# A change to a kernel

A Trainium2 kernel in raw Bass for eight cores. Each change is traced through the code before it is run; then its result is given, and at the end why.

## The inputs

From the reference program:

~~~python
D_MODEL = 1024
BATCH = 8
SEQ = 2048
DEPTH = 2
N_MIXERS = 2
SB_HEADS = 16
SB_HEAD_DIM = D_MODEL // SB_HEADS
Q_BLOCK = 128
D_RNN = (D_MODEL * 5) // 4
LRU_BLOCKS = 10
LRU_BLOCK_W = D_RNN // LRU_BLOCKS
CONV_W = 4
LRU_C = 8.0
D_FF = ((8 * D_MODEL // 3 + 127) // 128) * 128
N_SUB = 3
MACARON_W = 0.5
EPS = 1e-6
N_SB_LAYERS = (DEPTH + 1) // 2
N_LRU_LAYERS = DEPTH // 2
def setup_inputs(seed: int = 0) -> dict:
    key = jax.random.key(seed)
    ks = jax.random.split(key, 24)
    D = D_MODEL
    f32 = jnp.float32
    nrm = lambda k, shape, s: jax.random.normal(k, shape, f32) * s
    x = nrm(ks[0], (BATCH, SEQ, D), 1.0)
    c = nrm(ks[1], (BATCH, D), 1.0)
    mod_w = nrm(ks[2], (DEPTH, D, N_SUB * 3 * D), 0.2 * D ** -0.5)
    mod_b = nrm(ks[3], (DEPTH, N_SUB * 3 * D), 0.05)
    norm_g = 1.0 + nrm(ks[4], (DEPTH, N_SUB, D), 0.02)
    ffn_w_gu = nrm(ks[5], (DEPTH, 2, D, 2 * D_FF), D ** -0.5)
    ffn_w_down = nrm(ks[6], (DEPTH, 2, D_FF, D), D_FF ** -0.5)
    sb_w_qkv = nrm(ks[7], (N_SB_LAYERS, D, 3 * D), D ** -0.5)
    sb_w_o = nrm(ks[8], (N_SB_LAYERS, D, D), D ** -0.5)
    lru_w_in = nrm(ks[9], (N_LRU_LAYERS, D, 2 * D_RNN), D ** -0.5)
    lru_conv_w = nrm(ks[10], (N_LRU_LAYERS, CONV_W, D_RNN), CONV_W ** -0.5)
    lru_conv_b = nrm(ks[11], (N_LRU_LAYERS, D_RNN), 0.02)
    lru_w_r = nrm(ks[12], (N_LRU_LAYERS, LRU_BLOCKS, LRU_BLOCK_W, LRU_BLOCK_W), LRU_BLOCK_W ** -0.5)
    lru_b_r = nrm(ks[13], (N_LRU_LAYERS, D_RNN), 0.1)
    lru_w_i = nrm(ks[14], (N_LRU_LAYERS, LRU_BLOCKS, LRU_BLOCK_W, LRU_BLOCK_W), LRU_BLOCK_W ** -0.5)
    lru_b_i = nrm(ks[15], (N_LRU_LAYERS, D_RNN), 0.1)
    a_c = jax.random.uniform(ks[16], (N_LRU_LAYERS, D_RNN), f32, 0.9, 0.999)
    a0 = a_c ** (1.0 / LRU_C)
    lru_lambda = jnp.log(a0) - jnp.log1p(-a0)
    lru_w_out = nrm(ks[17], (N_LRU_LAYERS, D_RNN, D), D_RNN ** -0.5)
    final_norm_g = 1.0 + nrm(ks[18], (D,), 0.02)
    return {"x": x, "c": c, "mod_w": mod_w, "mod_b": mod_b, "norm_g": norm_g,
            "ffn_w_gu": ffn_w_gu, "ffn_w_down": ffn_w_down,
            "sb_w_qkv": sb_w_qkv, "sb_w_o": sb_w_o,
            "lru_w_in": lru_w_in, "lru_conv_w": lru_conv_w, "lru_conv_b": lru_conv_b,
            "lru_w_r": lru_w_r, "lru_b_r": lru_b_r, "lru_w_i": lru_w_i, "lru_b_i": lru_b_i,
            "lru_lambda": lru_lambda, "lru_w_out": lru_w_out, "final_norm_g": final_norm_g}
~~~

## The kernel

This version passes the check below. Parts that the changes do not touch are left out, as marked.

~~~python
import contextlib
import numpy as np
import concourse.bass as bass
import concourse.mybir as mybir
from concourse.bass_utils import run_bass_kernel_spmd
F32 = mybir.dt.float32
BF16 = mybir.dt.bfloat16
AF = mybir.ActivationFunctionType
ALU = mybir.AluOpType
EPS = 1e-6
LRU_C = 8.0
S, D, DFF, DRNN, DEPTH = 2048, 1024, 2816, 1280, 2
KD, NT, NB, KF, KR = D // 128, S // 512, S // 128, DFF // 128, DRNN // 128
NU = 18
GROUPS = ((0, 8), (8, 8), (16, 6))
NSLOT, SLOT = 3, 4096
TH = S // 2
O_C = 0
O_MODB = KD
O_G = O_MODB + DEPTH * 9 * KD
O_FG = O_G + DEPTH * 3 * KD
O_CW = O_FG + KD
O_CB = O_CW + KR * 4
O_BR = O_CB + KR
O_BI = O_BR + KR
O_LAM = O_BI + KR
NSM = O_LAM + KR
NCONST = 4 * 128
class Sig:
    def __init__(self, nc, name, known):
        self.sem = nc.alloc_semaphore(name=name)
        self.name = name
        self.n = 0
        self.at = {}
        self.known = known
    def mark(self, key, step=1):
        self.n += step
        self.at[key] = self.n
        return step
    def value(self, key):
        if self.known is None:
            return 1
        return self.known[self.name][key]
class Line:
    def __init__(self, h):
        self.h = h
        self.seen = {}
    def wait_ge(self, sig, key):
        v = sig.value(key)
        if v > self.seen.get(sig.name, 0):
            self.seen[sig.name] = v
            self.h.wait_ge(sig.sem, v)
def host_consts():
    j = np.arange(128)[:, None]
    s = np.arange(128)[None, :]
    ones = np.ones((128, 128), np.float32)
    negUI = -(j >= s).astype(np.float32)
    negLs = -(j < s).astype(np.float32)
    tri = (j < s).astype(np.float32)
    return np.ascontiguousarray(np.concatenate([ones, negUI, negLs, tri], axis=1))
def colmajor(v):
    v = np.asarray(v, np.float32).reshape(-1, 128)
    return np.ascontiguousarray(v.T)
def host_smalls(b, inputs):
    sm = np.zeros((128, NSM), np.float32)
    sm[:, O_C:O_C + KD] = colmajor(inputs["c"][b])
    for l in range(DEPTH):
        sm[:, O_MODB + l * 9 * KD: O_MODB + (l + 1) * 9 * KD] = colmajor(inputs["mod_b"][l])
        sm[:, O_G + l * 3 * KD: O_G + (l + 1) * 3 * KD] = colmajor(inputs["norm_g"][l].reshape(-1))
    sm[:, O_FG:O_FG + KD] = colmajor(inputs["final_norm_g"])
    cw = np.asarray(inputs["lru_conv_w"][0], np.float32)
    sm[:, O_CW:O_CW + KR * 4] = cw.T.reshape(KR, 128, 4).transpose(1, 0, 2).reshape(128, KR * 4)
    for o, nm in ((O_CB, "lru_conv_b"), (O_BR, "lru_b_r"), (O_BI, "lru_b_i"), (O_LAM, "lru_lambda")):
        sm[:, o:o + KR] = colmajor(inputs[nm][0])
    return sm
def downs(g):
    return [(0, 512), (512, 512)] if g == len(GROUPS) - 1 else [(o, 256) for o in range(0, D, 256)]
def mod_pumps():
    at = {("norm", 0, 0): [(0, u) for u in range(4)]}
    todo = [(0, u) for u in range(4, NU)]
    for g, (g0, gn) in enumerate(GROUPS):
        for pu in range(gn // 2):
            at["pu", 0, 0, g, pu] = [todo.pop(0)] if todo else []
        for du in range(len(downs(g))):
            at["du", 0, 0, g, du] = [todo.pop(0)] if todo and g < 2 else []
    assert not todo
    return at
PUMPS = mod_pumps()
LRU_ITS = [(half, ug) for half in range(2) for ug in range(KR // 2)]
NEXT = {(0, 0): (0, 1), (0, 1): (0, 2), (0, 2): (1, 0), (1, 0): (1, 1), (1, 1): (1, 2), (1, 2): (2, 0)}
LO_PARTS = (range(0, 6), range(6, KR))
LO_AT = {3: (0, 0, 0), 4: (0, 0, 1), 5: (0, 1, 0), 6: (0, 1, 1), 8: (1, 0, 0), 9: (1, 0, 1)}
def lo_groups(og):
    return [(o, t) for o in range(4 * og, 4 * og + 4) for t in range(2)]
def keyblocks(qc):
    return list(range(4 * qc + 3, -1, -1))
def first_col(qc, kb):
    return max(0, 128 * (kb - 4 * qc))
STEPS = [(hg, hp, qc, kb) for hg in range(4) for hp in range(2) for qc in range(NT) for kb in keyblocks(qc)]
FIRST = {}
for _i, (_hg, _hp, _qc, _kb) in enumerate(STEPS):
    FIRST.setdefault((_hg, _hp, _qc), _i)
LAST = {(hg, hp, qc): FIRST[hg, hp, qc] + 4 * qc + 3 for hg, hp, qc in FIRST}
def side_jobs():
    jobs = []
    mods = [(1, u) for u in range(NU)]
    def qk(hg, hp, t):
        for kind in ("q", "k"):
            jobs.append(((kind, hg, hp, t), ("qk", hg, hp), 2, 4, FIRST[hg, 0, 0] if hp else FIRST.get((hg - 1, 1, 0), -1),
                         FIRST[hg, hp, t] - 4))
    def v(hg, tb):
        jobs.append((("v", hg, tb), ("v", hg), 1, 4, FIRST[hg - 1, 0, 0] + 2 if hg else -1, FIRST[hg, 0, tb // 4] + 1 - tb % 4))
    def wo(hg, t, first, due):
        for o in range(KD):
            jobs.append((("wo", hg, o, t), ("wo", hg), 1, 2, first, due))
    def mod(n):
        for _ in range(n):
            l, u = mods.pop(0)
            jobs.append((("mod", l, u), ("mod", l, u), 2, 3, 0, len(STEPS) - 2))
# ... lines 120 to 138 left out
def side_plan(jobs):
# ... lines 140 to 144 left out
    for i in range(-1, len(STEPS)):
# ... lines 146 to 148 left out
        while todo and (late >= 0 or (credit >= todo[0][3] and todo[0][4] <= i)):
            n, p, parts, cost, first, due = todo.pop(0)
            assert first <= i
            at[i].append((n, p, p == parts - 1))
            credit = max(credit - cost, -6)
            late -= 1
    assert not todo
    return at
JOBS = side_jobs()
SIDE = side_plan(JOBS)
JOB_NO = {job[0]: n for n, job in enumerate(JOBS)}
JOB_OUT = {"q": "qkv_set", "k": "qkv_set", "v": "qkv_set", "wo": "x_set", "mod": "mod_add"}
def weight_units(T):
    gu = [T["ffn_w_gu"][l, f].rearrange("(k p) c -> p k c", p=128) for l in range(2) for f in range(2)]
    qkv = T["sb_w_qkv"][0].rearrange("(k p) c -> p k c", p=128)
    win = T["lru_w_in"][0].rearrange("(k p) c -> p k c", p=128)
    units = []
    def mods(place):
        for l, u in PUMPS.get(place, []):
            src = T["mod_w"][l].rearrange("(k p) c -> p k c", p=128)[:, :, u * 512:(u + 1) * 512]
            units.append((("mod", l, u), [(src, 0, KD, 512)], "mod_mm", (l, u)))
    def ffn(l, f):
        for g, (g0, gn) in enumerate(GROUPS):
            for pu in range(gn // 2):
                c0 = (g0 + 2 * pu) * 128
                wgu = gu[l * 2 + f]
                units.append((("gu", l, f, g, pu),
                              [(wgu[:, :, c0:c0 + 256], 0, KD, 256),
                               (wgu[:, :, DFF + c0:DFF + c0 + 256], KD * 256, KD, 256)],
                              "up_mm", (l, f, g0 + 2 * pu + 1, NT - 1)))
                mods(("pu", l, f, g, pu))
            wd = T["ffn_w_down"][l, f][g0 * 128:(g0 + gn) * 128, :].rearrange("(k p) c -> p k c", p=128)
            for du, (c0, cn) in enumerate(downs(g)):
                units.append((("down", l, f, g, du), [(wd[:, :, c0:c0 + cn], 0, gn, cn)],
                              "down_mm", (l, f, g, (c0 + cn) // 128 - 1, NT - 1)))
                mods(("du", l, f, g, du))
    mods(("norm", 0, 0))
    ffn(0, 0)
    for job, unit, parts, cost, first, due in JOBS:
        if units[-1][0] == unit or units[-2][0] == unit:
            continue
        if unit[0] == "qk":
            c0 = (2 * unit[1] + unit[2]) * 128
            units.append((unit, [(qkv[:, :, c0:c0 + 128], 0, KD, 128), (qkv[:, :, D + c0:D + c0 + 128], KD * 128, KD, 128)],
                          "side_mm", ("k", unit[1], unit[2], NT - 1)))
        elif unit[0] == "v":
            c0 = 2 * D + unit[1] * 256
            units.append((unit, [(qkv[:, :, c0:c0 + 256], 0, KD, 256)], "side_mm", ("v", unit[1], NB - 1)))
        elif unit[0] == "wo":
            wo = T["sb_w_o"][0][unit[1] * 256:unit[1] * 256 + 256, :].rearrange("(k p) c -> p k c", p=128)
            units.append((unit, [(wo, 0, 2, D)], "side_mm" if unit[1] < 3 else "wo_mm", ("wo", unit[1], KD - 1, NT - 1)))
        else:
            src = T["mod_w"][unit[1]].rearrange("(k p) c -> p k c", p=128)[:, :, unit[2] * 512:(unit[2] + 1) * 512]
# ... lines 202 to 206 left out
    def lo(half, part, og):
        ks = LO_PARTS[part]
        src = T["lru_w_out"][0][ks[0] * 128:(ks[-1] + 1) * 128, og * 512:og * 512 + 512].rearrange("(k p) c -> p k c", p=128)
        units.append((("lo", half, part, og), [(src, 0, len(ks), 512)], "lo_mm", (half, part, 4 * og + 3, 1)))
    def win_unit(kind, i, c0):
        units.append(((kind, i), [(win[:, :, c0:c0 + 256], 0, KD, 256)], kind + "_mm", (i, 1)))
    win_unit("xb", 0, DRNN)
# ... lines 214 to 224 left out
SIGS = ("consts_in", "cbf_in", "x_in0", "x_in1", "x_in2", "x_in3", "w_in0", "w_in1", "w_in2", "out0", "out1",
# ... lines 226 to 234 left out
def build_once(known):
    nc = bass.Bass("TRN2", target_bir_lowering=False)
    T = {}
    for name, shape in (("x", [D, S]), ("smalls", [128, NSM]), ("consts", [128, NCONST]),
# ... lines 239 to 242 left out
        T[name] = nc.dram_tensor(name, shape, F32, kind="ExternalInput").ap()
    out_ap = nc.dram_tensor("out", [D, S], F32, kind="ExternalOutput").ap()
    sig = {n: Sig(nc, n, known) for n in SIGS}
    def sb(name, shape, dt):
        return nc.alloc_sbuf_tensor(name, list(shape), dt)
    xT = sb("xT", [128, KD, S], F32)
    hT = sb("hT", [128, KD, S], BF16)
# ... lines 250 to 267 left out
    pairs = [nc.alloc_psum_tensor(f"bank{i}", [128, 2, 512], F32) for i in range(4)]
    banks = [pairs[i // 2][:, i % 2, :] for i in range(8)]
    def scratch(*tiles):
        with contextlib.ExitStack() as stack:
            return [stack.enter_context(nc.sbuf_tensor(n, list(shape), dt)) for n, shape, dt in tiles]
    actT, sg0, sg1, onT0, onT1 = scratch(
        ("actT", [128, 8, S], BF16), ("sg0", [128, 512], F32), ("sg1", [128, 512], F32),
        ("onT0", [128, KD, 512], F32), ("onT1", [128, KD, 512], F32))
    onT = [onT0, onT1]
    sgs = [sg0, sg1]
# ... lines 278 to 289 left out
    units = weight_units(T)
    slot_of = {u[0]: i % NSLOT for i, u in enumerate(units)}
    def wview(unit, off, a, b):
        return wslots[slot_of[unit]][:, off:off + a * b].rearrange("p (a b) -> p a b", a=a)
    def cols(t):
        return slice(t * 512, (t + 1) * 512)
    def x_final(l, sub, t):
        return {(0, 0): ("x", t), (0, 1): ("f", 0, 0, 2, KD - 1, t), (0, 2): ("wo", 3, KD - 1, t),
                (1, 0): ("f", 0, 1, 2, KD - 1, t), (1, 1): ("f", 1, 0, 2, KD - 1, t),
                (1, 2): ("lo", t // 2, 1, KD - 1, t % 2), (2, 0): ("f", 1, 1, 2, KD - 1, t)}[l, sub]
    PHASES = ((0, 0), (0, 1), (0, 2), (1, 0), (1, 1), (1, 2))
    def tensor_engine(h):
        q = Line(h)
        def mm(out, lhsT, rhs, first, final, skip=False):
            return h.matmul(out, lhsT=lhsT, rhs=rhs, start=first, stop=final, skip_group_check=skip)
        def wait_unit(unit):
            q.wait_ge(sig[f"w_in{slot_of[unit]}"], unit)
        def mod_unit(l, u, b, before):
            wait_unit(("mod", l, u))
            if before is not None:
                q.wait_ge(*before)
            wv = wview(("mod", l, u), 0, KD, 512)
            for fl in range(4):
                for k in range(KD):
                    ins = mm(banks[b][:, fl:fl + 1], wv[:, k, fl * 128:(fl + 1) * 128], cact[:, k:k + 1], k == 0, k == KD - 1)
            ins.then_inc(sig["mod_mm"].sem, sig["mod_mm"].mark((l, u)))
        def pump(place, b, before):
            for l, u in PUMPS.get(place, []):
                mod_unit(l, u, b, before)
                before = (sig["mod_add"], (l, u))
        def norm_sum(l, sub, t):
            q.wait_ge(sig["sq_set"], (l, sub, t))
            if t > 0:
                q.wait_ge(sig["inv_set"], (l, sub, t - 1))
            for k in range(KD):
                ins = mm(banks[7][:], ones_bf, sq[:, k, :], k == 0, k == KD - 1)
            ins.then_inc(sig["norm_mm"].sem, sig["norm_mm"].mark((l, sub, t)))
        def first_norm():
            q.wait_ge(sig["cbf_in"], 0)
            norm_sum(0, 0, 0)
            q.wait_ge(sig["cact_set"], 0)
            pump(("norm", 0, 0), 6, None)
            for t in range(1, NT):
                norm_sum(0, 0, t)
        def ffn(l, f):
            sub = 2 * f
            nl, nsub = NEXT[l, sub]
            n = 0
            nd = 0
            pumped = (sig["mod_add"], (0, 3))
            for g, (g0, gn) in enumerate(GROUPS):
                for pu in range(gn // 2):
                    unit = ("gu", l, f, g, pu)
                    wait_unit(unit)
                    wg, wu = wview(unit, 0, KD, 256), wview(unit, KD * 256, KD, 256)
                    for cc in range(2):
                        fa = g0 + 2 * pu + cc
                        for t in range(NT):
                            r = n % 2
                            q.wait_ge(sig["h_set"], (l, sub, t))
                            if n >= 2:
                                q.wait_ge(sig["silu_set"], (l, f, n - 2))
                            for k in range(KD):
                                ins = mm(banks[r][:], wg[:, k, cc * 128:(cc + 1) * 128], hT[:, k, cols(t)], k == 0, k == KD - 1)
                            ins.then_inc(sig["gate_up_mm"].sem, sig["gate_up_mm"].mark((l, f, fa, t)))
                            if n >= 2:
                                q.wait_ge(sig["act_set"], (l, f, n - 2))
                            for k in range(KD):
                                ins = mm(banks[2 + r][:], wu[:, k, cc * 128:(cc + 1) * 128], hT[:, k, cols(t)], k == 0, k == KD - 1)
                            ins.then_inc(sig["up_mm"].sem, sig["up_mm"].mark((l, f, fa, t)))
                            n += 1
                    pump(("pu", l, f, g, pu), 6, pumped)
                    if PUMPS.get(("pu", l, f, g, pu)):
                        pumped = (sig["mod_add"], PUMPS["pu", l, f, g, pu][-1])
                for du, (c0, cn) in enumerate(downs(g)[:4 if g < 2 else 0]):
                    unit = ("down", l, f, g, du)
                    wait_unit(unit)
                    for o in (2 * du, 2 * du + 1):
                        for t in range(NT):
                            down(l, f, g, unit, c0, cn, o, t, nd)
                            nd += 1
                    pump(("du", l, f, g, du), 6, pumped)
                    if PUMPS.get(("du", l, f, g, du)):
                        pumped = (sig["mod_add"], PUMPS["du", l, f, g, du][-1])
            for t in range(NT):
                for o in range(KD):
                    du = o // 4
                    unit = ("down", l, f, 2, du)
                    wait_unit(unit)
                    down(l, f, 2, unit, *downs(2)[du], o, t, nd)
                    nd += 1
                    if o == 3 and t > 0:
                        norm_sum(nl, nsub, t - 1)
            norm_sum(nl, nsub, NT - 1)
        def down(l, f, g, unit, c0, cn, o, t, nd):
            g0, gn = GROUPS[g]
            wd = wview(unit, 0, gn, cn)
            if nd >= 2:
                q.wait_ge(sig["x_set"], ("n", l, f, nd - 2))
            q.wait_ge(sig["act_set"], (l, f, (g0 + gn - 1) * NT + t))
            for k in range(gn):
                ins = mm(banks[4 + nd % 2][:], wd[:, k, o * 128 - c0:(o + 1) * 128 - c0], actT[:, k, cols(t)], k == 0, k == gn - 1)
            ins.then_inc(sig["down_mm"].sem, sig["down_mm"].mark((l, f, g, o, t)))
        def side(i):
            for n, p, done in SIDE[i]:
                job, unit, parts = JOBS[n][:3]
                kind = job[0]
                bank = banks[4 + n % 3]
                if p == 0:
                    wait_unit(unit)
                    if n >= 3:
                        before = JOBS[n - 3][0]
                        q.wait_ge(sig[JOB_OUT[before[0]]], before[1:] if before[0] == "mod" else before)
                if kind in ("q", "k"):
                    hg, hp, t = job[1:]
                    q.wait_ge(sig["h_set"], (0, 1, t))
                    wqk = wview(unit, 0 if kind == "q" else KD * 128, KD, 128)
                    for k in range(4 * p, 4 * p + 4):
                        ins = mm(bank, wqk[:, k, :], hT[:, k, cols(t)], k == 0, k == KD - 1)
                elif kind == "v":
                    hg, tb = job[1:]
                    q.wait_ge(sig["h_set"], (0, 1, tb // 4))
                    wv = wview(unit, 0, KD, 256)
                    for k in range(KD):
# ... lines 414 to 425 left out
                if done and kind == "mod":
                    ins.then_inc(sig["mod_mm"].sem, sig["mod_mm"].mark(job[1:]))
                elif done:
                    ins.then_inc(sig["side_mm"].sem, sig["side_mm"].mark(job))
        def attention():
            def z_mm(i):
# ... lines 432 to 437 left out
                for s in range(2):
                    pr = slice(64 * s, 64 * s + 64)
                    ins = mm(banks[s][:, c:512], kT[pr, hp, kb * 128:(kb + 1) * 128],
                             qT[pr, hp, qc * 512 + c:qc * 512 + 512], True, True)
                ins.then_inc(sig["z_mm"].sem, sig["z_mm"].mark(i))
            def r_mm(i, m, part):
                hg, hp, qc, kb = STEPS[i]
                c = first_col(qc, kb)
                for s in range(2):
                    ins = mm(banks[2 + s][:, c:512], m, sp_sb[i % 2][:, s, c:512], False, True, skip=True)
                ins.then_inc(sig["r_mm"].sem, sig["r_mm"].mark((i, part)))
            def r_zero():
                for s in range(2):
                    mm(banks[2 + s], zeros_bf[:, :], hT[:, 0, 0:512], True, True)
            def o_mm(i):
# ... lines 453 to 462 left out
                for s in range(2):
                    ins = mm(banks[7][64 * s:64 * s + 64, c:512], vv[hg % 2][:, kb, hp * 128 + s * 64:hp * 128 + s * 64 + 64],
                             w_sb[i % 2][:, s, c:512], False, True, skip=True)
                ins.then_inc(sig["o_mm"].sem, sig["o_mm"].mark(i))
            last = len(STEPS) - 1
            q.wait_ge(sig["zeros_set"], 0)
# ... lines 469 to 490 left out
            for o in range(KD):
                if o >= 4:
                    q.wait_ge(sig["x_set"], ("wo", 3, o - 4, NT - 1))
                for k in range(2):
                    ins = mm(banks[o % 4], wo[:, k, o * 128:(o + 1) * 128], oT[:, k, cols(NT - 1)], k == 0, k == 1)
                ins.then_inc(sig["wo_mm"].sem, sig["wo_mm"].mark(("wo", 3, o, NT - 1)))
            for t in range(NT):
                norm_sum(0, 2, t)
        def lru():
            last = len(LRU_ITS) - 1
            def xbranch(i, c, ts):
# ... lines 502 to 506 left out
                for t in ts:
                    q.wait_ge(sig["h_set"], (1, 1, 2 * half + t))
                    for k in range(KD):
                        ins = mm(banks[t], wx[:, k, c * 128:(c + 1) * 128], hT[:, k, cols(2 * half + t)], k == 0, k == KD - 1)
                if ts[-1] == 1:
                    ins.then_inc(sig["xb_mm"].sem, sig["xb_mm"].mark((i, c)))
            def gates_ri(i, c, t):
                n_ = 2 * LRU_ITS[i][1] + c
                q.wait_ge(sig["xcb_set"], (i, c))
                for j in range(2):
# ... lines 517 to 526 left out
                    ins = mm(banks[6 + j], wri[:, w0:w0 + 128], xcb[c][:, cols(t)], True, True)
                    ins.then_inc(sig["ri_mm"].sem, sig["ri_mm"].mark((i, c, t, j)))
            def gate(i, c):
                half, ug = LRU_ITS[i]
# ... lines 531 to 534 left out
                for t in range(2):
                    q.wait_ge(sig["h_set"], (1, 1, 2 * half + t))
                    for k in range(KD):
                        ins = mm(banks[2 + 2 * c + t], wga[:, k, c * 128:(c + 1) * 128], hT[:, k, cols(2 * half + t)], k == 0, k == KD - 1)
                ins.then_inc(sig["gate_mm"].sem, sig["gate_mm"].mark((i, c)))
            def out_group(half, part, o, t, bank):
                unit = ("lo", half, part, o // 4)
# ... lines 542 to 545 left out
                for n, k in enumerate(ks):
                    ins = mm(bank, wo[:, n, o % 4 * 128:o % 4 * 128 + 128], yT[:, k, cols(t)], n == 0, n == len(ks) - 1)
                ins.then_inc(sig["lo_mm"].sem, sig["lo_mm"].mark((half, part, o, t)))
            def out_proj(i, which):
                half, part, og = LO_AT[i]
# ... lines 551 to 601 left out
    def scalar_engine(h):
        q = Line(h)
        def act(out, in_, func, name, key, **kw):
            h.activation(out=out, in_=in_, func=func, **kw).then_inc(sig[name].sem, sig[name].mark(key))
        def square(l, sub, t):
            final = x_final(l, sub, t)
            if final[0] == "x":
                q.wait_ge(sig[f"x_in{t}"], t)
            else:
                q.wait_ge(sig["x_set"], final)
            if t > 0:
                q.wait_ge(sig["norm_mm"], (l, sub, t - 1))
            act(sq[:], xT[:, :, cols(t)], AF.Square, "sq_set", (l, sub, t))
        def shifted(l, sub, t, ks):
            q.wait_ge(sig["mod_fin"], (l, sub))
            for k in ks:
                q.wait_ge(sig["ntmp_set"], (l, sub, t, k))
                c = sub * 3 * KD + k
                act(hT[:, k, cols(t)], ntmp[k % 2][:], AF.Identity, "h_set", (l, sub, t) if k == KD - 1 else (l, sub, t, k),
                    bias=modv[l][:, c:c + 1], scale=1.0)
        def inv_root(l, sub, t):
            q.wait_ge(sig["norm_mm"], (l, sub, t))
            act(banks[7][:], banks[7][:], AF.Ln, "log_set", (l, sub, t), bias=float(D * EPS), scale=1.0)
            q.wait_ge(sig["log_set"], (l, sub, t))
            if t >= 2:
                q.wait_ge(sig["ntmp_set" if l < 2 else "on_set"], (l, sub, t - 2, KD - 1) if l < 2 else (t - 2, KD - 1))
            act(inv[t % 2][:], banks[7][:], AF.Exp, "inv_set", (l, sub, t), scale=-0.5)
        def norm(l, sub, ts):
            for t in ts:
                if t > ts[0]:
                    inv_root(l, sub, t - 1)
                    if l < 2:
                        shifted(l, sub, t - 1, range(0, 4))
                square(l, sub, t)
                if t > ts[0] and l < 2:
                    shifted(l, sub, t - 1, range(4, KD))
            inv_root(l, sub, ts[-1])
            if l < 2:
                shifted(l, sub, ts[-1], range(KD))
        def ffn(l, f):
            for n in range(KF * NT):
                q.wait_ge(sig["gate_up_mm"], (l, f, n // NT, n % NT))
                if n >= 2:
                    q.wait_ge(sig["act_set"], (l, f, n - 2))
                act(sgs[n % 2][:], banks[n % 2][:], AF.Silu, "silu_set", (l, f, n))
            norm(*NEXT[l, 2 * f], range(NT))
        def attention():
            def e_op(i):
                c = first_col(*STEPS[i][2:])
                q.wait_ge(sig["z_mm"], i)
                if i >= 3:
                    q.wait_ge(sig["w_set"], i - 3)
                act(e_sb[i % 3][:, :, c:512], pairs[0][:, :, c:512], AF.Exp, "e_set", i, scale=0.125)
            def sp_op(i):
                qc, kb = STEPS[i][2:]
                c = first_col(qc, kb)
                if kb >= 4 * qc:
                    q.wait_ge(sig["tri_set"], i)
                else:
                    q.wait_ge(sig["e_set"], i)
                if i >= 2:
                    q.wait_ge(sig["r_mm"], (i - 2, "local" if i - 2 == LAST[STEPS[i - 2][:3]] else "rest"))
                act(sp_sb[i % 2][:, :, c:512], e_sb[i % 3][:, :, c:512], AF.Ln, "sp_set", i, bias=1.0, scale=1.0)
            def E_op(i):
                c = first_col(*STEPS[i][2:])
                q.wait_ge(sig["r_mm"], (i, "local"))
                if i >= 2:
                    q.wait_ge(sig["w_set"], i - 2)
                act(E_sb[i % 2][:, :, c:512], pairs[1][:, :, c:512], AF.Exp, "E_set", i)
            e_op(0)
            sp_op(0)
            for i in range(len(STEPS)):
                if i + 1 < len(STEPS):
                    e_op(i + 1)
                E_op(i)
                if i + 1 < len(STEPS):
                    sp_op(i + 1)
            norm(0, 2, range(NT))
        def lru():
            last = len(LRU_ITS) - 1
            def xbranch(i, c):
                half, ug = LRU_ITS[i]
                q.wait_ge(sig["xb_mm"], (i, c))
                if half == 0:
                    act(halo[:, 2 * ug + c, :], banks[1][:, 508:512], AF.Copy, "halo_set", (i, c))
                if i > 0:
                    q.wait_ge(sig["conv_set"], (i - 1, c, 3))
                act(xbp[c][:, 4:4 + TH].rearrange("p (a b) -> p a b", a=2), pairs[0][:, :, :], AF.Copy, "xb_set", (i, c))
            def cast(i, c):
                q.wait_ge(sig["conv_set"], (i, c, 3))
                if i > 0:
                    q.wait_ge(sig["ri_mm"], (i - 1, c, 1, 1))
                act(xcb[c][:, :], xc[c][:, :], AF.Copy, "xcb_set", (i, c))
# ... lines 695 to 702 left out
            def decay(i, c):
                n_ = 2 * LRU_ITS[i][1] + c
                q.wait_ge(sig["r_set"], (i, c, 1))
                act(ra[c][:, :], ra[c][:, :], AF.Exp, "a_set", (i, c), scale=lruc[:, n_:n_ + 1])
            def beta(i, c):
                q.wait_ge(sig["aa_set"], (i, c))
                act(bt[c], bt[c], AF.Sqrt, "beta_set", (i, c), bias=1.0, scale=-1.0)
            def gelu_gate(i, c):
                q.wait_ge(sig["gate_mm"], (i, c))
                if i > 0:
                    q.wait_ge(sig["y_set"], (i - 1, c))
                else:
                    q.wait_ge(sig["norm_mm"], (1, 1, NT - 1))
                act(gg[c].rearrange("p (a b) -> p a b", a=2), pairs[1 + c][:, :, :], AF.Gelu_apprx_tanh, "gelu_set", (i, c))
# ... lines 717 to 730 left out
                    cast(i + 1, 1)
                    gates_ri(i + 1, 0, 0)
                    gates_ri(i + 1, 0, 1)
                    gates_ri(i + 1, 1, 0)
                    if i + 2 <= last:
                        xbranch(i + 2, 1)
                    gates_ri(i + 1, 1, 1)
                    decay(i + 1, 0)
                    decay(i + 1, 1)
                    beta(i + 1, 0)
                    beta(i + 1, 1)
            q.wait_ge(sig["y_set"], (last, 1))
            norm(1, 2, range(NT))
        q.wait_ge(sig["consts_in"], 0)
        act(cact[:], sm[:, O_C:O_C + KD], AF.Silu, "cact_set", 0)
        norm(0, 0, range(NT))
        ffn(0, 0)
        attention()
        ffn(0, 1)
        ffn(1, 0)
        lru()
        ffn(1, 1)
    def vector_engine(h):
        q = Line(h)
        def done(ins, name, key):
            ins.then_inc(sig[name].sem, sig[name].mark(key))
        def mod_add(l, u, b):
            q.wait_ge(sig["mod_mm"], (l, u))
            ob = O_MODB + l * 9 * KD + u * 4
            done(h.tensor_tensor(out=modv[l][:, u * 4:(u + 1) * 4], in0=banks[b][:, 0:4], in1=sm[:, ob:ob + 4], op=ALU.add),
                 "mod_add", (l, u))
        def pump(place):
            for l, u in PUMPS.get(place, []):
                mod_add(l, u, 6)
        def mod_scale(l, sub):
            og = O_G + l * 3 * KD + sub * KD
            A = Asc[l][:, sub * KD:(sub + 1) * KD]
            q.wait_ge(sig["mod_add"], (l, 6 * sub + 3))
            done(h.scalar_tensor_tensor(out=A, in0=modv[l][:, (sub * 3 + 1) * KD:(sub * 3 + 2) * KD], scalar=1.0,
                                        in1=sm[:, og:og + KD], op0=ALU.add, op1=ALU.mult), "mod_fin", (l, sub, 0))
            q.wait_ge(sig["mod_fin"], (l, sub, 0))
            done(h.tensor_scalar(out=A, in0=A, scalar1=float(np.sqrt(D)), scalar2=None, op0=ALU.mult), "mod_fin", (l, sub))
        def mod_gate(l, sub):
            q.wait_ge(sig["mod_add"], (l, 6 * sub + 5))
            done(h.tensor_scalar(out=gsc[l][:, sub * KD:(sub + 1) * KD], in0=modv[l][:, (sub * 3 + 2) * KD:(sub * 3 + 3) * KD],
                                 scalar1=1.0, scalar2=1.0 if sub == 1 else 0.5, op0=ALU.add, op1=ALU.mult),
                 "mod_fin", (l, sub, "gate"))
            q.wait_ge(sig["mod_fin"], (l, sub, "gate"))
        def scaled(l, sub, t, k):
            final = x_final(l, sub, t)
            if final[0] == "x":
                q.wait_ge(sig[f"x_in{t}"], t)
            else:
                q.wait_ge(sig["x_set"], (*final[:-2], k, final[-1]))
            q.wait_ge(sig["inv_set"], (l, sub, t))
            if l == 2:
                q.wait_ge(sig["on_set"], "gain")
                if t >= 2:
                    q.wait_ge(sig[f"out{t % 2}"], t - 2)
                done(h.scalar_tensor_tensor(out=onT[t % 2][:, k, :], in0=xT[:, k, cols(t)], scalar=fgs[:, k:k + 1],
                                            in1=inv[t % 2][:], op0=ALU.mult, op1=ALU.mult), "on_set", (t, k))
                return
            q.wait_ge(sig["mod_fin"], (l, sub))
            n = t * KD + k - 2
            if n >= 0:
                q.wait_ge(sig["h_set"], (l, sub, n // KD) if n % KD == KD - 1 else (l, sub, n // KD, n % KD))
            done(h.scalar_tensor_tensor(out=ntmp[k % 2][:], in0=xT[:, k, cols(t)],
                                        scalar=Asc[l][:, sub * KD + k:sub * KD + k + 1], in1=inv[t % 2][:],
                                        op0=ALU.mult, op1=ALU.mult), "ntmp_set", (l, sub, t, k))
        def finish(l, sub, ts, update):
# ... lines 801 to 803 left out
            for t in ts:
                for o in range(KD):
                    update(o, t)
                    if o < 4 and t > ts[0] + 1:
                        scaled(l, sub, t - 2, 4 + o)
                    elif o >= 4 and t > ts[0]:
                        scaled(l, sub, t - 1, o - 4)
            for k in range(4, KD):
                scaled(l, sub, ts[-1] - 1, k)
            for k in range(KD):
                scaled(l, sub, ts[-1], k)
        def first_norm():
            done(h.memset(zeros_bf[:], 0.0), "zeros_set", 0)
            q.wait_ge(sig["consts_in"], 0)
            done(h.tensor_scalar(out=fgs[:, :], in0=sm[:, O_FG:O_FG + KD], scalar1=float(np.sqrt(D)), scalar2=None, op0=ALU.mult),
                 "on_set", "gain")
            pump(("norm", 0, 0))
            mod_scale(0, 0)
            for t in range(NT):
                for k in range(KD):
                    scaled(0, 0, t, k)
        def resid(l, sub, b, o, t, *keys):
            done(h.scalar_tensor_tensor(out=xT[:, o, cols(t)], in0=banks[b][:], scalar=gsc[l][:, sub * KD + o:sub * KD + o + 1],
                                        in1=xT[:, o, cols(t)], op0=ALU.mult, op1=ALU.add), "x_set", keys[0])
            for key in keys[1:]:
                sig["x_set"].at[key] = sig["x_set"].n
        def ffn(l, f):
            nd = 0
            for g, (g0, gn) in enumerate(GROUPS):
                for pu in range(gn // 2):
                    for cc in range(2):
                        fa = g0 + 2 * pu + cc
                        for t in range(NT):
                            n = fa * NT + t
                            q.wait_ge(sig["up_mm"], (l, f, fa, t))
                            q.wait_ge(sig["silu_set"], (l, f, n))
                            if g > 0:
                                q.wait_ge(sig["down_mm"], (l, f, g - 1, KD - 1, t))
                            done(h.tensor_tensor(out=actT[:, fa - g0, cols(t)], in0=banks[2 + n % 2][:], in1=sgs[n % 2][:], op=ALU.mult),
                                 "act_set", (l, f, n))
                    pump(("pu", l, f, g, pu))
                if (l, f, g) == (0, 0, 0):
                    mod_gate(0, 0)
                if g == 2:
                    break
                for o in range(KD):
                    for t in range(NT):
                        down_update(l, f, g, o, t, nd)
                        nd += 1
                    if o % 2:
                        pump(("du", l, f, g, o // 2))
            finish(*NEXT[l, 2 * f], range(NT), lambda o, t: down_update(l, f, 2, o, t, nd + t * KD + o))
        def down_update(l, f, g, o, t, nd):
            q.wait_ge(sig["down_mm"], (l, f, g, o, t))
            if g > 0:
                q.wait_ge(sig["x_set"], ("f", l, f, g - 1, o, t))
            resid(l, 2 * f, 4 + nd % 2, o, t, ("f", l, f, g, o, t), ("n", l, f, nd))
# ... lines 861 to 883 left out
        def attention():
            def tri_op(i):
                qc, kb = STEPS[i][2:]
                c = first_col(qc, kb)
                if kb >= 4 * qc:
                    q.wait_ge(sig["e_set"], i)
                    done(h.tensor_tensor(out=e_sb[i % 3][:, :, c:c + 128], in0=e_sb[i % 3][:, :, c:c + 128], in1=tri[:, :].unsqueeze(1).broadcast_to([128, 2, 128]), op=ALU.mult),
                         "tri_set", i)
            def w_op(i):
                qc, kb = STEPS[i][2:]
                c = first_col(qc, kb)
                q.wait_ge(sig["E_set"], i)
                if kb >= 4 * qc:
                    q.wait_ge(sig["tri_set"], i)
                if i >= 2:
                    q.wait_ge(sig["o_mm"], i - 2)
                done(h.tensor_tensor(out=w_sb[i % 2][:, :, c:512], in0=e_sb[i % 3][:, :, c:512], in1=E_sb[i % 2][:, :, c:512], op=ALU.mult),
                     "w_set", i)
            def o_out(i):
                hg, hp, qc, kb = STEPS[i]
                q.wait_ge(sig["o_mm"], i)
                if hg > 0:
                    q.wait_ge(sig["side_mm"], ("wo", hg - 1, KD - 1, qc))
                done(h.tensor_copy(out=oT[:, hp, cols(qc)], in_=banks[7]), "o_set", (hg, hp, qc))
            side(-1)
            tri_op(0)
            for i in range(len(STEPS)):
                crowded = len(SIDE[i - 1]) > 3
                if i > 0 and crowded:
                    side(i - 1)
                if i + 1 < len(STEPS):
                    tri_op(i + 1)
                if i > 0 and i - 1 == LAST[STEPS[i - 1][:3]]:
                    o_out(i - 1)
                if i > 0 and not crowded:
                    side(i - 1)
                w_op(i)
            side(len(STEPS) - 1)
            o_out(len(STEPS) - 1)
            for o in range(KD):
                q.wait_ge(sig["wo_mm"], ("wo", 3, o, NT - 1))
                q.wait_ge(sig["x_set"], ("wo", 2, o, NT - 1))
                resid(0, 1, o % 4, o, NT - 1, ("wo", 3, o, NT - 1))
            mod_scale(0, 2)
            mod_gate(0, 2)
            for t in range(NT):
                for k in range(KD):
                    scaled(0, 2, t, k)
        def lru():
            last = len(LRU_ITS) - 1
            def head(i, c):
                half, ug = LRU_ITS[i]
                if half == 1:
                    q.wait_ge(sig["halo_set"], (i - 5, c))
                    q.wait_ge(sig["conv_set"], (i - 1, c, 3))
                    done(h.tensor_copy(out=xbp[c][:, 0:4], in_=halo[:, 2 * ug + c, :]), "head_set", (i, c))
# ... lines 940 to 979 left out
            def update(half, part, o, t, b):
                q.wait_ge(sig["lo_mm"], (half, part, o, t))
                if part:
                    q.wait_ge(sig["x_set"], ("lo", half, 0, o, t))
                resid(1, 1, b, o, 2 * half + t, ("lo", half, part, o, t))
            def updates(i, which):
                half, part, og = LO_AT[i]
                for g in which:
                    update(half, part, *lo_groups(og)[g], 6 + g % 2)
# ... lines 989 to 1027 left out
    def gpsimd_engine(h):
        q = Line(h)
        h.dma_start(out=cbf[:], in_=T["consts"][:, 0:384]).then_inc(sig["cbf_in"].sem, sig["cbf_in"].mark(0, 16))
        state = {"next": 0}
        def load_to(n):
            while state["next"] < min(n, len(units)):
                i = state["next"]
                name, pieces = units[i][:2]
                if i >= NSLOT:
                    q.wait_ge(sig[units[i - NSLOT][2]], units[i - NSLOT][3])
                s_in = sig[f"w_in{i % NSLOT}"]
                for src, off, a, b in pieces:
                    dst = wslots[i % NSLOT][:, off:off + a * b].rearrange("p (a b) -> p a b", a=a)
                    h.dma_start(out=dst, in_=src).then_inc(s_in.sem, s_in.mark(name, 16))
                state["next"] += 1
        index = {u[0]: i for i, u in enumerate(units)}
        def ix(i, c):
            q.wait_ge(sig["conv_set"], (i, c, 3))
            q.wait_ge(sig["i_set"], (i, c, 1))
            h.tensor_tensor(out=ib[c][:, :], in0=ib[c][:, :], in1=xc[c][:, :], op=ALU.mult).then_inc(
                sig["ix_set"].sem, sig["ix_set"].mark((i, c)))
        def aa(i, c):
            q.wait_ge(sig["a_set"], (i, c))
            if i > 0:
                q.wait_ge(sig["y_set"], (i - 1, c))
            else:
                q.wait_ge(sig["h_set"], (1, 1, NT - 1))
            h.tensor_tensor(out=bt[c], in0=ra[c][:, :], in1=ra[c][:, :], op=ALU.mult).then_inc(
                sig["aa_set"].sem, sig["aa_set"].mark((i, c)))
        last = len(LRU_ITS) - 1
        for i in range(-1, last):
            load_to(index["gate", i + 1] + (2 if i in LO_AT else 1))
            if i + 3 <= last:
                load_to(index["xb", i + 3] + 1)
            ix(i + 1, 0)
            load_to(index["gate", i + 2] + 1 if i + 2 <= last else index["lo", 1, 1, 0] + 1)
            ix(i + 1, 1)
            aa(i + 1, 0)
            aa(i + 1, 1)
        load_to(len(units))
    def sync_engine(h):
        q = Line(h)
        c_in = sig["consts_in"]
        h.dma_start(out=sm[:], in_=T["smalls"][:, :]).then_inc(c_in.sem, c_in.mark(0, 16))
        h.dma_start(out=tri[:], in_=T["consts"][:, 384:512]).then_inc(c_in.sem, c_in.mark(0, 16))
        xsrc = T["x"].rearrange("(k p) s -> p k s", p=128)
        for t in range(NT):
            if t > 0:
                q.wait_ge(sig["mod_mm"], (0, t))
            x_in = sig[f"x_in{t}"]
            h.dma_start(out=xT[:, :, cols(t)], in_=xsrc[:, :, cols(t)]).then_inc(x_in.sem, x_in.mark(t, 16))
        dst = out_ap.rearrange("(k p) s -> p k s", p=128)
        for t in range(NT):
            o_out = sig[f"out{t % 2}"]
            for k0 in range(0, KD, 4):
                q.wait_ge(sig["on_set"], (t, k0 + 3))
                h.dma_start(out=dst[:, k0:k0 + 4, cols(t)], in_=onT[t % 2][:, k0:k0 + 4, :]).then_inc(o_out.sem, o_out.mark(t, 16))
        q.wait_ge(sig["out0"], NT - 2)
        q.wait_ge(sig["out1"], NT - 1)
    with nc.Block() as block:
        block.tensor(tensor_engine)
        block.scalar(scalar_engine)
        block.vector(vector_engine)
        block.gpsimd(gpsimd_engine)
        block.sync(sync_engine)
    return nc, {n: s.at for n, s in sig.items()}
def build_program():
    _, known = build_once(None)
    nc, _ = build_once(known)
    return nc
_W_NAMES = ["mod_w", "ffn_w_gu", "ffn_w_down", "sb_w_qkv", "sb_w_o", "lru_w_in", "lru_w_r", "lru_w_i", "lru_w_out"]
def make_in_maps(inputs, B):
# ... lines 1100 to 1108 left out
_CACHE = {}
def kernel(**inputs):
    B = np.asarray(inputs["x"]).shape[0]
    if "nc" not in _CACHE:
        _CACHE["nc"] = build_program()
    in_maps = make_in_maps(inputs, B)
    res = run_bass_kernel_spmd(_CACHE["nc"], in_maps, core_ids=list(range(B)))
    return np.stack([np.ascontiguousarray(np.asarray(r["out"], np.float32).T) for r in res.results], axis=0)
~~~

## The check

Each version is built for the chip and then run in the instruction-level simulator with its race detector on. The run must end, and the outputs must be finite and agree with the reference within bounds. A version can fail by a data race, a semaphore race, a deadlock, NaN or inf, wrong values, a read of memory that it has not written, or a refusal by the build. The simulator fills memory that was never written with NaN and refuses most reads of bytes that still belong to an earlier tile.

## Change 1, to the kernel above

~~~diff
--- before.py
+++ after.py
@@ -75,6 +75,16 @@
     return sm
 def downs(g):
     return [(0, 512), (512, 512)] if g == len(GROUPS) - 1 else [(o, 256) for o in range(0, D, 256)]
+def up_blocks(g):
+    pus = list(range(GROUPS[g][1] // 2))
+    return [pus[:2]] + [[pu] for pu in pus[2:]] if g == 0 else [[pu] for pu in pus]
+def up_order(g, pus):
+    if len(pus) == 2:
+        return [(pu, cc, t) for t in range(NT) for pu in pus for cc in range(2)]
+    return [(pu, cc, t) for pu in pus for cc in range(2) for t in range(NT)]
+UP_ALL = [(GROUPS[g][0] + 2 * pu + cc, t) for g in range(len(GROUPS)) for pus in up_blocks(g) for pu, cc, t in up_order(g, pus)]
+UP_NO = {ft: n for n, ft in enumerate(UP_ALL)}
+FIRST_NORM = {4 * t - 2: t for t in range(1, NT)}
 def mod_pumps():
     at = {("norm", 0, 0): [(0, u) for u in range(4)]}
     todo = [(0, u) for u in range(4, NU)]
@@ -169,14 +179,16 @@
             units.append((("mod", l, u), [(src, 0, KD, 512)], "mod_mm", (l, u)))
     def ffn(l, f):
         for g, (g0, gn) in enumerate(GROUPS):
-            for pu in range(gn // 2):
-                c0 = (g0 + 2 * pu) * 128
-                wgu = gu[l * 2 + f]
-                units.append((("gu", l, f, g, pu),
-                              [(wgu[:, :, c0:c0 + 256], 0, KD, 256),
-                               (wgu[:, :, DFF + c0:DFF + c0 + 256], KD * 256, KD, 256)],
-                              "up_mm", (l, f, g0 + 2 * pu + 1, NT - 1)))
-                mods(("pu", l, f, g, pu))
+            for pus in up_blocks(g):
+                for pu in pus:
+                    c0 = (g0 + 2 * pu) * 128
+                    wgu = gu[l * 2 + f]
+                    units.append((("gu", l, f, g, pu),
+                                  [(wgu[:, :, c0:c0 + 256], 0, KD, 256),
+                                   (wgu[:, :, DFF + c0:DFF + c0 + 256], KD * 256, KD, 256)],
+                                  "up_mm", (l, f, g0 + 2 * pu + 1, NT - 1)))
+                for pu in pus:
+                    mods(("pu", l, f, g, pu))
             wd = T["ffn_w_down"][l, f][g0 * 128:(g0 + gn) * 128, :].rearrange("(k p) c -> p k c", p=128)
             for du, (c0, cn) in enumerate(downs(g)):
                 units.append((("down", l, f, g, du), [(wd[:, :, c0:c0 + cn], 0, gn, cn)],
@@ -329,38 +341,37 @@
             norm_sum(0, 0, 0)
             q.wait_ge(sig["cact_set"], 0)
             pump(("norm", 0, 0), 6, None)
-            for t in range(1, NT):
-                norm_sum(0, 0, t)
         def ffn(l, f):
             sub = 2 * f
             nl, nsub = NEXT[l, sub]
-            n = 0
             nd = 0
             pumped = (sig["mod_add"], (0, 3))
             for g, (g0, gn) in enumerate(GROUPS):
-                for pu in range(gn // 2):
-                    unit = ("gu", l, f, g, pu)
-                    wait_unit(unit)
-                    wg, wu = wview(unit, 0, KD, 256), wview(unit, KD * 256, KD, 256)
-                    for cc in range(2):
+                for pus in up_blocks(g):
+                    for pu, cc, t in up_order(g, pus):
+                        unit = ("gu", l, f, g, pu)
+                        wait_unit(unit)
+                        wg, wu = wview(unit, 0, KD, 256), wview(unit, KD * 256, KD, 256)
                         fa = g0 + 2 * pu + cc
-                        for t in range(NT):
-                            r = n % 2
-                            q.wait_ge(sig["h_set"], (l, sub, t))
-                            if n >= 2:
-                                q.wait_ge(sig["silu_set"], (l, f, n - 2))
-                            for k in range(KD):
-                                ins = mm(banks[r][:], wg[:, k, cc * 128:(cc + 1) * 128], hT[:, k, cols(t)], k == 0, k == KD - 1)
-                            ins.then_inc(sig["gate_up_mm"].sem, sig["gate_up_mm"].mark((l, f, fa, t)))
-                            if n >= 2:
-                                q.wait_ge(sig["act_set"], (l, f, n - 2))
-                            for k in range(KD):
-                                ins = mm(banks[2 + r][:], wu[:, k, cc * 128:(cc + 1) * 128], hT[:, k, cols(t)], k == 0, k == KD - 1)
-                            ins.then_inc(sig["up_mm"].sem, sig["up_mm"].mark((l, f, fa, t)))
-                            n += 1
-                    pump(("pu", l, f, g, pu), 6, pumped)
-                    if PUMPS.get(("pu", l, f, g, pu)):
-                        pumped = (sig["mod_add"], PUMPS["pu", l, f, g, pu][-1])
+                        n = UP_NO[fa, t]
+                        r = n % 2
+                        q.wait_ge(sig["h_set"], (l, sub, t))
+                        if n >= 2:
+                            q.wait_ge(sig["silu_set"], (l, f, n - 2))
+                        for k in range(KD):
+                            ins = mm(banks[r][:], wg[:, k, cc * 128:(cc + 1) * 128], hT[:, k, cols(t)], k == 0, k == KD - 1)
+                        ins.then_inc(sig["gate_up_mm"].sem, sig["gate_up_mm"].mark((l, f, n)))
+                        if n >= 2:
+                            q.wait_ge(sig["act_set"], (l, f, n - 2))
+                        for k in range(KD):
+                            ins = mm(banks[2 + r][:], wu[:, k, cc * 128:(cc + 1) * 128], hT[:, k, cols(t)], k == 0, k == KD - 1)
+                        ins.then_inc(sig["up_mm"].sem, sig["up_mm"].mark((l, f, fa, t)))
+                        if (l, f) == (0, 0) and n in FIRST_NORM:
+                            norm_sum(0, 0, FIRST_NORM[n])
+                    for pu in pus:
+                        pump(("pu", l, f, g, pu), 6, pumped)
+                        if PUMPS.get(("pu", l, f, g, pu)):
+                            pumped = (sig["mod_add"], PUMPS["pu", l, f, g, pu][-1])
                 for du, (c0, cn) in enumerate(downs(g)[:4 if g < 2 else 0]):
                     unit = ("down", l, f, g, du)
                     wait_unit(unit)
@@ -386,7 +397,7 @@
             wd = wview(unit, 0, gn, cn)
             if nd >= 2:
                 q.wait_ge(sig["x_set"], ("n", l, f, nd - 2))
-            q.wait_ge(sig["act_set"], (l, f, (g0 + gn - 1) * NT + t))
+            q.wait_ge(sig["act_set"], (l, f, UP_NO[g0 + gn - 1, t]))
             for k in range(gn):
                 ins = mm(banks[4 + nd % 2][:], wd[:, k, o * 128 - c0:(o + 1) * 128 - c0], actT[:, k, cols(t)], k == 0, k == gn - 1)
             ins.then_inc(sig["down_mm"].sem, sig["down_mm"].mark((l, f, g, o, t)))
@@ -639,8 +650,12 @@
             if l < 2:
                 shifted(l, sub, ts[-1], range(KD))
         def ffn(l, f):
-            for n in range(KF * NT):
-                q.wait_ge(sig["gate_up_mm"], (l, f, n // NT, n % NT))
+            for n, (fa, t) in enumerate(UP_ALL):
+                if (l, f) == (0, 0) and n in FIRST_NORM:
+                    square(0, 0, FIRST_NORM[n])
+                    inv_root(0, 0, FIRST_NORM[n])
+                    shifted(0, 0, FIRST_NORM[n], range(KD))
+                q.wait_ge(sig["gate_up_mm"], (l, f, n))
                 if n >= 2:
                     q.wait_ge(sig["act_set"], (l, f, n - 2))
                 act(sgs[n % 2][:], banks[n % 2][:], AF.Silu, "silu_set", (l, f, n))
@@ -743,7 +758,9 @@
             norm(1, 2, range(NT))
         q.wait_ge(sig["consts_in"], 0)
         act(cact[:], sm[:, O_C:O_C + KD], AF.Silu, "cact_set", 0)
-        norm(0, 0, range(NT))
+        square(0, 0, 0)
+        inv_root(0, 0, 0)
+        shifted(0, 0, 0, range(KD))
         ffn(0, 0)
         attention()
         ffn(0, 1)
@@ -819,9 +836,8 @@
                  "on_set", "gain")
             pump(("norm", 0, 0))
             mod_scale(0, 0)
-            for t in range(NT):
-                for k in range(KD):
-                    scaled(0, 0, t, k)
+            for k in range(KD):
+                scaled(0, 0, 0, k)
         def resid(l, sub, b, o, t, *keys):
             done(h.scalar_tensor_tensor(out=xT[:, o, cols(t)], in0=banks[b][:], scalar=gsc[l][:, sub * KD + o:sub * KD + o + 1],
                                         in1=xT[:, o, cols(t)], op0=ALU.mult, op1=ALU.add), "x_set", keys[0])
@@ -830,18 +846,21 @@
         def ffn(l, f):
             nd = 0
             for g, (g0, gn) in enumerate(GROUPS):
-                for pu in range(gn // 2):
-                    for cc in range(2):
+                for pus in up_blocks(g):
+                    for pu, cc, t in up_order(g, pus):
                         fa = g0 + 2 * pu + cc
-                        for t in range(NT):
-                            n = fa * NT + t
-                            q.wait_ge(sig["up_mm"], (l, f, fa, t))
-                            q.wait_ge(sig["silu_set"], (l, f, n))
-                            if g > 0:
-                                q.wait_ge(sig["down_mm"], (l, f, g - 1, KD - 1, t))
-                            done(h.tensor_tensor(out=actT[:, fa - g0, cols(t)], in0=banks[2 + n % 2][:], in1=sgs[n % 2][:], op=ALU.mult),
-                                 "act_set", (l, f, n))
-                    pump(("pu", l, f, g, pu))
+                        n = UP_NO[fa, t]
+                        if (l, f) == (0, 0) and n in FIRST_NORM:
+                            for k in range(KD):
+                                scaled(0, 0, FIRST_NORM[n], k)
+                        q.wait_ge(sig["up_mm"], (l, f, fa, t))
+                        q.wait_ge(sig["silu_set"], (l, f, n))
+                        if g > 0:
+                            q.wait_ge(sig["down_mm"], (l, f, g - 1, KD - 1, t))
+                        done(h.tensor_tensor(out=actT[:, fa - g0, cols(t)], in0=banks[2 + n % 2][:], in1=sgs[n % 2][:], op=ALU.mult),
+                             "act_set", (l, f, n))
+                    for pu in pus:
+                        pump(("pu", l, f, g, pu))
                 if (l, f, g) == (0, 0, 0):
                     mod_gate(0, 0)
                 if g == 2:
@@ -1072,8 +1091,10 @@
         h.dma_start(out=tri[:], in_=T["consts"][:, 384:512]).then_inc(c_in.sem, c_in.mark(0, 16))
         xsrc = T["x"].rearrange("(k p) s -> p k s", p=128)
         for t in range(NT):
-            if t > 0:
-                q.wait_ge(sig["mod_mm"], (0, t))
+            if t == 1:
+                q.wait_ge(sig["mod_mm"], (0, 2))
+            elif t > 1:
+                q.wait_ge(sig[f"x_in{t - 1}"], t - 1)
             x_in = sig[f"x_in{t}"]
             h.dma_start(out=xT[:, :, cols(t)], in_=xsrc[:, :, cols(t)]).then_inc(x_in.sem, x_in.mark(t, 16))
         dst = out_ap.rearrange("(k p) s -> p k s", p=128)
~~~

### Trace

1. Diff, in order.
 - New `up_blocks`, `up_order`, `UP_ALL`, `UP_NO`, `FIRST_NORM`: the order of the up-projection groups. Group 0 pairs pu 0 and 1 and runs t outermost.
 - `weight_units.ffn`: gu0 and gu1 become adjacent, with their mod units after both; this touches the weight slots and `w_in*`.
 - Tensor `first_norm`: norm sums for t=1..3 go. `ffn` follows the new order, adds `norm_sum(0, 0, ...)` (bank 7, `sq`) and keys `gate_up_mm` by n. `down` waits on `UP_NO`.
 - Scalar: the first norm covers t=0 only; the rest goes into `ffn`.
 - Vector: the same split; act ops take the new order.
 - Sync: the waits before x loads 1..3 change.

2. Order tables. Group 0, block [0,1]: n = 4t + 2pu + cc, so (fa 0,t 0)=0, (1,0)=1, (2,0)=2, (3,0)=3, (0,1)=4, and last (3,3)=15. Then pu 2: fa 4 gives 16..19, and fa 7 gives 28..31. From there n = 4fa+t, up to (21,3)=87. `FIRST_NORM` is {2:1, 6:2, 10:3}. Tile t is first needed at n=4t, two groups after its norm entry. All three engines run the same list.

3. Weight slots. Units 0..3 are mods (0,0)..(0,3); gu0 is 4 (slot 1), gu1 is 5 (slot 2), mod (0,4) is 6 (slot 0), mod (0,5) is 7 (slot 1), gu2 is 8 (slot 2). Can gu0 be overwritten while group 0 still alternates? Unit 7 waits on unit 4's release, `"up_mm", (l, f, g0 + 2 * pu + 1, NT - 1)` = (1,3), at n=13. gu0's last reader is that group, since n=14,15 are fa 2,3. Unit 8 waits for (3,3), n=15, the last reader of gu1. Unit 6 waits for `mod_mm` (0,3), which is before the ffn. Both pair units are resident without a release from the pair itself. In later ffns gu1 reuses the slot of a unit two before gu0, consumed before this ffn's groups, so no cycle there.

4. `w_in1` counts: unit 1 adds 16, gu0 adds 32, so gu0 waits for 48. Could unit 7's increments help meet it? Unit 7 is issued only after n=13, and the tensor queue passed 48 before n=0. Repeated `wait_unit` calls drop out through `seen`.

5. Does the interleaving deadlock at n=2? Tensor: groups 0 and 1 need `h_set (0,0,0)`, produced by the scalar t=0 shift and vector t=0 scaling, both before their ffns. Group 2 gate needs `silu_set` 0, its up part `act_set` 0; then `norm_sum(0,0,1)` needs `sq_set (0,0,1)` and `inv_set (0,0,0)`. Scalar: silu 0, silu 1, then square 1, which needs only x and `norm_mm (0,0,0)`. Nothing there needs tensor group 2. The sum frees `inv_root`, which frees vector `scaled(0,0,1,k)`, placed before act 2 and after acts 0 and 1. Scalar shifts follow, then silu 2, then act 2. Tensor group 3 waits for silu 1 and act 1; group 4 waits for `h_set (0,0,1)` and silu 2. The chain advances.

6. Middle and last trips. n=6 runs t=2: silu 5 and act 5 precede the norm on scalar and vector, and neither needs group 6. n=10 runs t=3 likewise; n=12 takes t=3. At n=16 onward every h wait is already met. No engine waits for something behind its own blocked instruction.

7. Bank 7 and `sq`. Does a sum overwrite bank 7 while scalar uses it? `q.wait_ge(sig["inv_set"], (l, sub, t - 1))` precedes it, and `inv_set` marks the Exp that reads the bank last. `sq` reuse waits for `norm_mm (l, sub, t-1)`. The next phase's `square(0,1,0)` has no such wait, but scalar already waited for `norm_mm (0,0,3)` in `inv_root`. The next `norm_sum(0,1,0)` omits the inv wait; tensor passed `h_set (0,0,3)` at n=12, which follows that Exp. Up groups use banks 0..3, so scalar's bank 7 accesses stay apart under the Trainium skill's PSUM rule (collisions go by bank and quadrant).

8. `ntmp` and `inv`. For t=1,k=0, n=6 and vector waits for `h_set (0,0,0,6)`, before ntmp[0] is rewritten. `inv_root` at t=2 waits for `ntmp_set (0,0,0,7)`. Writes to hT at tile t+1 are disjoint from the tile being read.

9. Banks 0..3 and `sgs`. Gate n waits for silu n-2 and up n for act n-2 with r=n%2; silu n waits for act n-2. But n=1 formerly waited for h tile 1 and now only tile 0: can bank 1 or 3 still have a reader from the phase before? After attention, `norm_sum(0, 2, t)` runs for all t; its `sq_set` waits on the ("wo",3,7,t) updates, and the `resid` calls precede vector's scaling, so `h_set (0,2,0)` covers them. Between ffns, the final `norm_sum` waits for the last x update, and `down` waited for every act. For lru, the end of tensor `lru` is left out; the printed `x_final` has the t=3 square wait for the last lo update, but where the sums sit is unseen.

10. actT. Is a down matmul too early? It waits `UP_NO[g0 + gn - 1, t]`: group 0 gives 28+t, past all of n=0..15 and every fa ≤7 for tile t. Vector increments in its FIFO, so the count covers earlier acts. Group 1 writes still wait for `down_mm (l, f, 0, 7, t)`. At a new ffn, vector's `finish` waited for group 2's downs, and the first act follows silu 0 and up 0, hence the earlier tensor and scalar work on aliased scratch.

11. Mod pumps. After n=15 tensor pumps (0,4) after `mod_add` (0,3), then (0,5) after (0,4), on bank 6. Vector adds them in the same order. `mod_gate(0, 0)` waits `mod_add (0,5)`, already pumped. The first norm's scale and shift use units 0..3 only, added in `pump(("norm", 0, 0))`.

12. x loads. Load 1 waits for `mod_mm (0,2)`, which needs no later x; loads 2 and 3 wait on the preceding x semaphore, a full 16. Square and scaled still wait for `x_in{t}`, each semaphore having one load. `resid` on tile t comes after tensor saw `h_set (0,0,3)`, so scalar's reads of xT in the first norm are over.

13. Keys. `gate_up_mm` is marked (l,f,n) and read as such in scalar `ffn`; `up_mm` keeps (l,f,fa,t), matching vector and release waits. New operands are the old ones reordered, so engine legality holds; no buffer grows.

14. Weighing: no printed fault survives. The riskiest new access is `norm_sum` into bank 7 inside the up loop, closed by the `inv_set` and `sq_set` waits and by placing the scalar norm before silu n. Left-out scratch lines leave a small doubt about buffers now live together. The forecast is a pass.

Verdict before the run: it passes the check (chance of passing: 90 in 100).

### Result

The version passed the check.

## Why change 1 passed

A near version deadlocked:

~~~text
DeadlockException: Deadlock detected!
simulate(): machine quiescent with 5 timeline(s) still parked — deadlock:
  Core 0: ACT waits for SP, SP waits for PE, PE waits for ACT.
  Core 0: ACT is stuck at I-17895 (EventSemaphore, just before kernel.py:616): x_in1 (Sem103) is 0 and must be >= 16. SP I-27912 (DMACopy, kernel.py:1110) would add 16, but comes 1 instruction after I-27911, where SP is stuck.
  Core 0: SP is stuck at I-27911 (EventSemaphore, just before kernel.py:1110): mod_mm (Sem113) is 0 and must be >= 3. PE I-99 (Matmult, kernel.py:315) would add 1, but comes 42 instructions after I-57, where PE is stuck; 35 more instructions would add to it.
[cut]
~~~

From that version to this one (the hunks that bear on the fault; 3 others are left out):

~~~diff
--- before.py
+++ after.py
@@ -340,5 +341,4 @@
             norm_sum(0, 0, 0)
             q.wait_ge(sig["cact_set"], 0)
-            norm_sum(0, 0, 1)
             pump(("norm", 0, 0), 6, None)
         def ffn(l, f):
@@ -369,4 +367,6 @@
                             ins = mm(banks[2 + r][:], wu[:, k, cc * 128:(cc + 1) * 128], hT[:, k, cols(t)], k == 0, k == KD - 1)
                         ins.then_inc(sig["up_mm"].sem, sig["up_mm"].mark((l, f, fa, t)))
+                        if (l, f) == (0, 0) and n in FIRST_NORM:
+                            norm_sum(0, 0, FIRST_NORM[n])
                     for pu in pus:
                         pump(("pu", l, f, g, pu), 6, pumped)
@@ -650,23 +650,10 @@
             if l < 2:
                 shifted(l, sub, ts[-1], range(KD))
-        def first_norm(t):
-            if t == 0:
-                square(0, 0, 0)
-                inv_root(0, 0, 0)
-                square(0, 0, 1)
-                shifted(0, 0, 0, range(KD))
-                inv_root(0, 0, 1)
-                square(0, 0, 2)
-            else:
-                shifted(0, 0, t, range(KD))
-                if t == 1:
-                    inv_root(0, 0, 2)
-                    square(0, 0, 3)
-                elif t == 2:
-                    inv_root(0, 0, 3)
         def ffn(l, f):
             for n, (fa, t) in enumerate(UP_ALL):
-                if (l, f) == (0, 0) and t > 0 and UP_ALL.index((0, t)) == n:
-                    first_norm(t)
+                if (l, f) == (0, 0) and n in FIRST_NORM:
+                    square(0, 0, FIRST_NORM[n])
+                    inv_root(0, 0, FIRST_NORM[n])
+                    shifted(0, 0, FIRST_NORM[n], range(KD))
                 q.wait_ge(sig["gate_up_mm"], (l, f, n))
                 if n >= 2:
@@ -772,5 +759,7 @@
         q.wait_ge(sig["consts_in"], 0)
         act(cact[:], sm[:, O_C:O_C + KD], AF.Silu, "cact_set", 0)
-        first_norm(0)
+        square(0, 0, 0)
+        inv_root(0, 0, 0)
+        shifted(0, 0, 0, range(KD))
         ffn(0, 0)
         attention()
~~~

The easiest place to break was the start: the sync engine holds x load 1 with `q.wait_ge(sig["mod_mm"], (0, 2))`, a count of 3, so nothing the tensor engine issues before `pump(("norm", 0, 0), 6, None)` may depend on x tile 1.

In the passing version's `first_norm` only the `cbf_in` wait, `norm_sum(0, 0, 0)` and the `cact_set` wait stand before that pump. The sum for tile 1 comes after the n=2 up group, through `if (l, f) == (0, 0) and n in FIRST_NORM:`.

The near version had `norm_sum(0, 0, 1)` ahead of the pump. It needs `sq_set (0,0,1)`, that square needs `x_in1`, and the load needs three mod units that follow on the same queue. The message shows it: ACT parked on `x_in1` at 0 of 16, SP on `mod_mm` at 0 of 3, PE at I-57, 42 instructions before I-99. Two waits, eight sum matmuls, one weight wait and 32 mod matmuls, I-57 to I-99, put I-57 on the `sq_set` wait. That placement comes from the count, since the printed part of the message says that PE waits for ACT but does not name the semaphore.

The rule comes from the code and the message: a producer behind a blocked instruction on one in-order queue cannot release it. The kernel before change 1 also pumped before its later sums.

On a chip. No chip run of this version is shown, and a pass in the simulator leaves that open.

The trace in hindsight. The forecast was right. Step 12 decided it, "Load 1 waits for `mod_mm (0,2)`, which needs no later x", with step 5, where square 1 "needs only x and `norm_mm (0,0,0)`"; together they rule out the cycle that the near version met. Step 14 ranked bank 7 as the riskiest access, while the near run broke on a sum placed ahead of the mod units that release x load 1. Step 9 left the end of tensor `lru` open and step 14 left the scratch lines open; the pass shows that neither failed in the simulated run, and the lines themselves remain unseen.

To carry over. When a kernel's opening normalisation is split or moved across queues, follow each gated input load to the instruction that releases it, and check that nothing earlier on that instruction's queue needs the loaded data.
